# A change to a kernel

A Trainium2 kernel in Tile. Each change is traced through the code before it is run; then its result is given, and at the end why.

## The inputs

From the reference program:

~~~python
D_MODEL = 1024
BATCH = 1
SEQ = 512
DEPTH = 1
CHUNK = 64
N_META = 16
EPS = 1e-6
D_MIX = D_MODEL
M_HEADS = 4
M_HEAD_DIM = (D_MIX // 2) // M_HEADS
M_WIDTH = M_HEADS * M_HEAD_DIM
CONV_W = 4
F_HEADS = 8
F_HEAD_DIM = (D_MIX - M_WIDTH) // F_HEADS
F_WIDTH = F_HEADS * F_HEAD_DIM
Q_BLOCK = 128
PROJ_SIZES = (M_WIDTH, M_WIDTH, M_WIDTH, M_WIDTH, M_HEADS, M_HEADS, F_WIDTH, F_WIDTH, F_WIDTH, F_HEADS)
PROJ_DIM = 4 * M_WIDTH + 2 * M_HEADS + 3 * F_WIDTH + F_HEADS
PEER_HEADS = 8
N_KEYS = 128
N_EXPERTS = N_KEYS * N_KEYS
PEER_TOPK = 16
PEER_QDIM = 256
PEER_HALF = PEER_QDIM // 2
PEER_TOKEN_BLOCK = 128
D_FF = 2816
FOURIER_GROUPS = 8
FOURIER_GROUP_DIM = 64
D_FOURIER = FOURIER_GROUPS * FOURIER_GROUP_DIM
D_SCONV = 512
SCONV_WIDTH = 3
DN_HEADS = 4
DN_HEAD_DIM = 128
D_DN = DN_HEADS * DN_HEAD_DIM
DN_CONV_WIDTH = 3
N_BRANCH = 3
PROJ_SIZES_2 = (D_FOURIER, 3 * D_SCONV, 3 * D_DN, D_DN, 2 * DN_HEADS, 2 * DN_HEADS, N_BRANCH * D_MODEL)
def setup_inputs(seed=0):
    out = dict(first_inputs(seed))
    for name, value in second_inputs(seed + 1).items():
        if name != "x":
            out[name + "_2"] = value
    return out
def setup_inputs(seed=0):
    import zlib
    import numpy as np
    out = dict(_drawn_inputs(seed))
    spreads = {}
    factors = {'b_igate': 8.0,
     'm_out_norm': 4.64,
     'f_q_norm': 8.0,
     'f_k_norm': 8.0,
     'norm_ffn': 5.503,
     'dn_norm_2': 4.165}
    for name, (base, spread) in spreads.items():
        noise = np.random.default_rng([zlib.crc32(name.encode()), seed]).standard_normal(out[name].shape)
        drawn = base * np.exp(spread * noise) if base else spread * noise
        out[name] = __import__('jax').numpy.asarray(drawn.astype(out[name].dtype))
    for name, factor in factors.items():
        out[name] = (out[name] * factor).astype(out[name].dtype)
    return out
~~~

## The kernel

This version passes the check below. Parts that the changes do not touch are left out, as marked.

~~~python
from contextlib import ExitStack
from functools import partial
import numpy as np
import concourse.bass as bass
import concourse.tile as tile
from concourse import mybir
from concourse._compat import with_exitstack
import concourse._compat as _compat
def _quiet(msg, *args, **kwargs):
    pass
_compat.warn_once_per_call_stack = _quiet
_compat.log.warn_once_per_call_stack = _quiet
# ... lines 13 to 17 left out
FR = mybir.dt.float32r
# ... lines 19 to 23 left out
OP = mybir.AluOpType
AX = mybir.AxisListType
PSUM = bass.MemoryType.PSUM
DRAM = bass.MemoryType.DRAM
D = 1024
KD = 8
SEQ = 512
META = 16
T = SEQ + META
# ... lines 33 to 35 left out
def halves(n):
    return ((0, 0, n // 2), (1, n // 2, n // 2))
def cuts(n):
    return [(c, min(128, n - c)) for c in range(0, n, 128)]
ORDER = (0, 1, 2, 5, 3, 6, 4, 7)
# ... lines 41 to 44 left out
        self.tc, self.pin = tc, False
# ... lines 46 to 49 left out
    def transpose(self, *a, **k):
        return self._run(self.tc.nc.tensor.transpose(*a, **k))
class Kern:
    def __init__(self, ctx, tc, a, out):
# ... lines 54 to 58 left out
        self.ident = c.tile([128, 128], F32, name="ident")
# ... lines 60 to 65 left out
        self.wp = ctx.enter_context(tc.tile_pool(name="wp", bufs=1))
        self.hdram = ctx.enter_context(tc.tile_pool(name="hdram", bufs=1, space=DRAM))
        self.open_h()
    def xtiles(self, n):
        return [[self.xp.tile([128, n], FR, name="%s%d" % (p, k), tag="%s%d" % (p, k)) for k in range(KD)]
                for p in ("xh", "xl")]
    def open_h(self, load=None):
        self.hpool = ExitStack()
        p = self.hpool.enter_context(self.tc.tile_pool(name="hp", bufs=1, side="right", reuse_waits="tile"))
# ... lines 75 to 87 left out
    def col(self, name, j=0):
        o = COLS[name][0] + j
        return self.cols[:, o:o + 1]
    def unit(self, src, n=1024, low="v"):
        nc = self.nc
        raw = self.wp.tile([128, 1024], F32, name="wr", bufs=3)
        wh = self.wp.tile([128, 1024], FR, name="wh", bufs=4)
        wl = self.wp.tile([128, 1024], FR, name="wl", bufs=4)
        nc.sync.dma_start(raw[:, :n], src)
        e = nc.vector if low == "v" else nc.gpsimd
        for x in (nc.scalar.activation(wh[:, :n], raw[:, :n], AF.Copy),
                  e.tensor_tensor(wl[:, :n], raw[:, :n], wh[:, :n].bitcast(F32), op=OP.subtract)):
            if x.ins.engine in self.held:
                self.tc.add_manual_dep(x.ins, self.held[x.ins.engine], mybir.DependencyInfo(
                    mybir.DependencyClass.NoSync, mybir.DependencyReason.DATA), reason="behind the start of a layer")
        return wh, wl
    def hold(self, e):
        self.held[e] = next(i.name for i in reversed(self.nc.cur_bb.bb.instructions) if i.engine == e)
    def mm3(self, out, wh, wl, xh, xl, first, last):
        t = self.pe
        return [t.matmul(out, wh, xh, start=first, stop=False), t.matmul(out, wh, xl, start=False, stop=False),
                t.matmul(out, wl, xh, start=False, stop=last)]
    def lin(self, ps, w, x, halves, nk, first=True, last=True, k0=0, m=128):
        wh, wl = w
        xh, xl = x
# ... lines 113 to 120 left out
    def lins(self, jobs, x, order):
        t = self.pe
        def step(sweep, i, j, n, k):
            for ps, w, halves in jobs:
                m = w[i].shape[1] // KD
                for hb, c0, c in halves:
                    t.matmul(ps[hb][:, :c], w[i][:, k * m:k * m + m], x[j][k][:, c0:c0 + c],
                             start=sweep == 0 and n == 0, stop=sweep == 2 and n == KD - 1)
        return [partial(step, sweep, i, j, n, k) for sweep, (i, j) in enumerate(((0, 0), (1, 0), (0, 1)))
                for n, k in enumerate(order)]
# ... lines 131 to 141 left out
        for _ in range(3):
# ... lines 143 to 151 left out
    def spread(self, ps, col, n):
        self.pe.transpose(ps[:, :n], col.to_broadcast([n, 128]), self.ident[:n, :n])
    def sumsq(self, pool, tag, tiles, n):
        nc = self.nc
        accs = []
        for i, x in enumerate(tiles):
            sq = pool.tile([128, n], F32, name="sq", tag=tag)
            nc.scalar.activation(sq, x, AF.Square)
            if i < 2:
                accs.append(sq)
            else:
                j = i % 3 // 2
                (nc.vector, nc.gpsimd)[j].tensor_tensor(accs[j], accs[j], sq, op=OP.add)
        return accs
    def split(self, dst_h, dst_l, src, g=None, parts="hl"):
        nc = self.nc
        if "h" in parts:
            nc.scalar.activation(dst_h, src, AF.Copy, scale=1.0 if g is None else g)
        if "l" in parts:
            if g is None:
                nc.vector.tensor_tensor(dst_l, src, dst_h.bitcast(F32), op=OP.subtract)
            else:
                nc.vector.scalar_tensor_tensor(dst_l, src, g, dst_h.bitcast(F32), op0=OP.mult, op1=OP.subtract)
    def block1(self):
        nc, tc, a = self.nc, self.tc, self.a
        v, s, t, gp = nc.vector, nc.scalar, self.pe, nc.gpsimd
        with ExitStack() as ctx:
            pool = lambda n, b=1, **k: ctx.enter_context(tc.tile_pool(name=n, bufs=b, reuse_waits="tile", **k))
            B = pool("b1")
            W2 = pool("b1w", 2)
            WA = pool("b1wa", 5)
            WB = pool("b1wb", 6)
            mm = pool("b1mm", 2, space=PSUM)
            at = pool("b1at", 4, space=PSUM)
            two = lambda x: x.rearrange("p (a b) -> p a b", a=2)
# ... lines 187 to 193 left out
            ws = []
# ... lines 195 to 203 left out
            first = [mm.tile([128, 2, 512], F32, name="mm") for _ in range(2)]
            accs = self.sumsq(WA, "ta", [x[:, k] for k in range(KD)], T)
            r = self.norm_rows(B, at, "at", accs, STILES)
            R = B.tile([128, T], F32, name="R")
# ... lines 208 to 275 left out
                ps = mm.tile([128, 2, 512], F32, name="mm")
# ... lines 277 to 303 left out
            t.transpose(ps0[:16, :META], frv[:META, 0], self.ident[:META, :META])
            frh = WA.tile([16, T], FR, name="frh", tag="ta")
            frl = WA.tile([16, T], FR, name="frl", tag="ta")
            self.split(frh[:, META:], frl[:, META:], ps[:16])
            self.split(frh[:, :META], frl[:, :META], ps0[:16, :META])
            for i in range(4):
                for hb, c0, n in HALVES:
# ... lines 311 to 314 left out
                    v.scalar_tensor_tensor(kc, kc, self.col("f_k_norm"), ps[:, :n], op0=OP.mult, op1=OP.mult)
# ... lines 316 to 318 left out
                v.scalar_tensor_tensor(fq[:, i], fq[:, i], self.col("f_q_norm"), ps, op0=OP.mult, op1=OP.mult)
            def tm(u0, tiles, evac):
                us = [self.unit(a["w1t"][u0 + i]) for i in range(4)]
                for j in tiles:
                    c0, n = STILES[j]
                    ps = mm.tile([128, 2, 512], F32, name="mm")
                    for k in range(KD):
                        wh, wl = (w[:, (k % 2) * 512:(k % 2) * 512 + 512] for w in us[k // 2])
                        self.mm3(ps[:n, 0], xh[k][:, c0:c0 + n], xl[k][:, c0:c0 + n], wh, wl,
# ... lines 328 to 330 left out
            tm(0, range(5), lambda j, n, ps: s.activation(vf[:n, j], ps, AF.Copy, scale=r[:n, j:j + 1]))
            def fox(h):
                i, P = h // 2, slice(64 * (h % 2), 64 * (h % 2) + 64)
# ... lines 334 to 337 left out
                for j in range(1, 5):
                    c0 = STILES[j][0]
                    q = fq[P, i, c0 - META:c0 - META + 128]
                    p = WB.tile([128, T], F32, name="p", tag="tb")
# ... lines 342 to 360 left out
                    for jj in range(1, j + 1):
                        t.transpose(tp[:, 128 * jj - 128:128 * jj], p[:, STILES[jj][0]:STILES[jj][0] + 128], self.ident)
                    t.transpose(pm[:META, 128 * j - 128:128 * j], p[:, :META], self.ident)
# ... lines 364 to 366 left out
                    else:
                        s.activation(pT, tp[:, :128 * j], AF.Copy)
# ... lines 369 to 373 left out
                for j in range(4):
                    vs = slice(64 * h, 64 * h + 64)
# ... lines 376 to 383 left out
            mkk, mq = self.h[:, :4], self.h[:, 4:, :SEQ]
            for u in range(8):
# ... lines 386 to 388 left out
                v.tensor_tensor(two(z[:, 4:]), ps[:, :, :264], R2, op=OP.mult)
                isq, i = u >= 4, u % 4
                o0, n = (META, SEQ) if isq else (0, T)
                f = 4 * i if isq else 16 + 4 * i
                y = WA.tile([128, T], F32, name="cy", tag="ta")
                v.tensor_scalar(y[:, :n], z[:, 1 + o0:1 + o0 + n], self.col("conv_qk", f), None, op0=OP.mult)
                for w in range(1, 4):
                    v.scalar_tensor_tensor(y[:, :n], z[:, 1 + w + o0:1 + w + o0 + n], self.col("conv_qk", f + w),
# ... lines 397 to 400 left out
            tm(4, range(5), lambda j, n, ps: s.activation(
                vm[:n, j, :, :128], ps.rearrange("p (h d) -> p h d", h=4), AF.Copy, scale=r[:n, j:j + 1]))
            hss = B.tile([128, 4, 4], F32, name="hss")
            ym = B.tile([128, 4, 512], F32, name="ym", tag="fk")
            def mlstm(h):
# ... lines 406 to 408 left out
                bmr = WB.tile([128, 512], F32, name="bmr", tag="tb")
                s.activation(bmr, ps, AF.Copy)
                bmd = WB.tile([128, 4, 128], F32, name="bmd", tag="tb")
# ... lines 412 to 414 left out
                for j, (c0, n) in enumerate(STILES):
                    t0 = max(c0 - META, 0)
                    N = 512 - t0
                    S = at.tile([128, 512], F32, name="at")
                    t.matmul(S[:n, :N], mkk[:, h, c0:c0 + n], mq[:, h, t0:], start=True, stop=True)
                    e = WB.tile([128, 512], F32, name="e", tag="tb")
# ... lines 421 to 459 left out
            yh, yl = self.xtiles(SEQ)
            def out_of(y, f, k):
                ps = at.tile([128, 512], F32, name="at")
                for j in range(4):
                    t.transpose(ps[:, j * 128:(j + 1) * 128], y[:, j, 128 * f:128 * f + 128], self.ident)
                self.split(yh[k], yl[k], ps)
            for f in range(4):
                out_of(yf, f, 4 + f)
            hms = B.tile([128, 16], F32, name="hms")
            v.tensor_scalar(hms, hss.rearrange("p a b -> p (a b)"), 1.0 / 128, EPS, op0=OP.mult, op1=OP.add)
            hr = self.rsqrt(B, hms, 16, tag="hr")
            for h in range(4):
                for j in range(4):
                    yv = ym[:, j, 128 * h:128 * h + 128]
# ... lines 474 to 488 stand in the diff
        self.token_sums(ps, accs, tiles)
        nt = len(tiles)
        ms = pool.tile([128, nt], F32, name=name + "ms")
        full = [j for j in range(nt) if tiles[j][1] == 128]
        for j in range(nt):
            n = tiles[j][1]
            if n < 128:
                v.memset(ms[:, j:j + 1], 1.0)
                v.tensor_scalar(ms[:n, j:j + 1], ps[:n, j:j + 1], 1.0 / D, EPS, op0=OP.mult, op1=OP.add)
# ... lines 498 to 512 stand in the diff
            dram = ctx.enter_context(tc.tile_pool(name="pd", bufs=1, space=DRAM))
            GB = 4
            TG = 32
            Hd = [dram.tile([128, GB, NT], F32, name="hd%d" % i) for i in range(NA // GB)]
# ... lines 517 to 523 stand in the diff
            hd3 = Z.tile([128, 128], F32, name="hd3")
            rows = {n: a[n].rearrange("a b d -> (a b) d") for n in ("u", "v")}
            got = []
            done = [0]
            def own(after):
                n = len(got)
                e, sl = ("u", "v")[n // 128], n % 128
                got.append(Z.tile([128, D], F32, name="row", bufs=AHEAD + 2))
                ld = gp.indirect_dma_start(out=got[n], out_offset=None, in_=rows[e],
                                           in_offset=bass.IndirectOffsetOnAxis(ap=ids[:, sl:sl + 1], axis=0))
                behind(ld, after)
                if n >= AHEAD:
# ... lines 536 to 539 left out
            def use(after):
# ... lines 541 to 543 left out
                row = got[n]
                if e == "u":
                    x = v.tensor_tensor_reduce(row, row, xtok, 1.0, 0.0, OP.mult, OP.add, hd3[:, sl:sl + 1])
                    if sl == 127:
                        s.activation(hd3, hd3, AF.Gelu)
                        v.tensor_tensor(hd3, hd3, gate3, op=OP.mult)
                elif sl == 0:
                    x = v.tensor_scalar(xtok, row, hd3[:, 0:1], None, op0=OP.mult)
                else:
                    x = v.scalar_tensor_tensor(xtok, row, hd3[:, sl:sl + 1], xtok, op0=OP.mult, op1=OP.add)
                behind(x, after)
            with ExitStack() as c1:
                pool1 = lambda n, b=1, **k: c1.enter_context(tc.tile_pool(name=n, bufs=b, reuse_waits="tile", **k))
                Q = pool1("pq")
                Q2 = pool1("pq2", 2)
                QT = pool1("pqt", 4)
# ... lines 560 to 578 stand in the diff
                gp.iota(iota_a, pattern=[[1, 16], [0, 128]], base=0, channel_multiplier=0,
                        allow_small_or_imprecise_dtypes=True)
                iota_k = Q.tile([128, 128, 4], F16, name="iota_k")
                gp.iota(iota_k, pattern=[[1, 128], [0, 4]], base=0, channel_multiplier=0,
                        allow_small_or_imprecise_dtypes=True)
                val = [Q.tile([128, 16, 16], F32, name="val%d" % j) for j in range(4)]
                idx = [Q.tile([128, 16, 16], U32, name="idx%d" % j) for j in range(4)]
                def dense(w, n):
                    ps = hp.tile([128, 512], F32, name="hp")
                    for k in range(KD):
                        last = self.mm3(ps[:, :n], w[0][:, k * 128:k * 128 + 128], w[1][:, k * 128:k * 128 + 128],
                                        xh[k][:, :n], xl[k][:, :n], k == 0, k == KD - 1)
                        if k == 0:
                            run[:] = last[:1]
                    run.append(last[2])
                    return ps[:, :n]
# ... lines 595 to 598 left out
                        behind(first, tail[0])
                    tail[:] = [last]
                filled = [0]
                def fill(n):
                    for i in range(filled[0], min(filled[0] + n, NA)):
                        ps = dense(self.unit(a["uT"][i], low="p"), NT)
                        follow(*run)
                        g = QT.tile([128, 512], F32, name="gl", tag="t2")
                        s.activation(g[:, :NT], ps, AF.Gelu)
                        nc.scalar.dma_start(Hd[i // GB][:, i % GB], g[:, :NT])
                        filled[0] += 1
# ... lines 610 to 616 stand in the diff
                    for j in range(4):
                        t.matmul(ss[:, j * 128:j * 128 + 128], q[:, j * 128:j * 128 + 128], kt, start=True, stop=True)
                    sc = QT.tile([128, 4, 128], F32, name="sc", tag="t2")
                    s.activation(sc.rearrange("p a b -> p (a b)"), ss, AF.Copy)
                    for j in range(4):
                        row = sc[:, j]
                        v.max(val[j][:, u, 0:8], row)
                        v.max_index(idx[j][:, u, 0:8], val[j][:, u, 0:8], row)
                        rw = Q2.tile([128, 128], F32, name="rw")
                        v.match_replace(rw, val[j][:, u, 0:8], row, -3e38)
                        v.max(val[j][:, u, 8:16], rw)
                        v.max_index(idx[j][:, u, 8:16], val[j][:, u, 8:16], rw)
                def pick(j):
                    cand = QB.tile([128, 8, 16, 16], F32, name="cand", tag="big", bufs=1)
# ... lines 631 to 633 left out
                    for h in range(8):
                        gp.tensor_tensor(cand[:, h], vv[:, h, 0][:, :, None].to_broadcast([128, 16, 16]),
                                        vv[:, h, 1][:, None, :].to_broadcast([128, 16, 16]), op=OP.add)
                        row = cand[:, h].rearrange("p a b -> p (a b)")
                        v.max(top[:, h, 0:8], row)
                        v.max_index(pos[:, h, 0:8], top[:, h, 0:8], row)
                        rw = Q2.tile([128, 256], F32, name="rw2")
                        v.match_replace(rw, top[:, h, 0:8], row, -3e38)
# ... lines 642 to 664 left out
                    for c in range(2):
                        ep = QB.tile([128, 2, 16, 128], BF, name="ep", tag="big", bufs=1)
# ... lines 667 to 677 left out
                    ps = sp.tile([128, 512], F32, name="sp")
                    fill(PF if j else P0)
                    first = t.transpose(ps[:, 256:384], gate, self.ident)
                    for c in range(2):
                        last = t.transpose(ps[:, c * 128:c * 128 + 128], rowsT[:, c], self.ident)
# ... lines 683 to 691 left out
                def gates(j, slot, gt):
                    for part in range(128 // TG):
                        G = QG.tile([128, 128, TG], F32, name="G")
                        for t0 in range(0, TG, 8):
# ... lines 696 to 703 left out
                            last = v.tensor_tensor(oh[:, 3], oh[:, 1], b(gt[:, 1]), op=OP.mult)
                            n = 16 * j + o // 8
                            fill(IF * (n + 1) // 48 - IF * n // 48 + (n == 0))
                            for g in range(2):
                                ps = gpp.tile([128, 4, 128], F32, name="gpp")
# ... lines 709 to 711 left out
                                s.activation(G[:, :, t0 + 4 * g:t0 + 4 * g + 4], ps.rearrange("p t i -> p i t"),
                                             AF.Copy, scale=1.0 / 32768)
                            step = 16 * j + o // 8 + 1
                            while len(got) < EARLY * step // (16 * ND):
# ... lines 716 to 720 left out
                fill(NA)
            with ExitStack() as c2:
                pool2 = lambda n, b=1, **k: c2.enter_context(tc.tile_pool(name=n, bufs=b, reuse_waits="tile", **k))
                E = pool2("px", 1)
# ... lines 725 to 728 left out
                def group(i):
                    gi = i // GB
                    if gi not in groups:
                        g = E.tile([128, NT // TG, GB, TG], F32, name="gi", bufs=4)
# ... lines 733 to 735 left out
                        if i < NA:
                            hg = E.tile([128, GB, NT], F32, name="hg", bufs=2)
# ... lines 738 to 740 left out
                def hidden(i):
                    hd = (Z if i - NA < 4 else E).tile([128, NT], F32, name="hd", bufs=4)
                    s.activation(hd, dense(self.unit(a["uT"][i], low="p"), NT), AF.Gelu)
                    return hd
                def weigh(i, hd):
                    g, hg = group(i)
                    if i < NA:
                        hd = hg[:, i % GB]
                    hv = hd.rearrange("p (a b) -> p a b", b=TG)
                    last = v.tensor_tensor(hv, hv, g[:, :, i % GB], op=OP.mult)
                    wh = E.tile([128, NT], FR, name="eh", bufs=6)
                    wl = E.tile([128, NT], FR, name="el", bufs=6)
                    self.split(wh, wl, hd)
                    return wh, wl, last
                def apply(i, w, first, last):
                    wh, wl, _ = w
                    vh, vl = self.unit(a["v"][i], low="p" if i < NA else "v")
                    for j in range(ND):
                        c = slice(128 * j, 128 * j + 128)
                        for n, (p, q) in enumerate(((wh, vh), (wh, vl), (wl, vh))):
# ... lines 761 to 764 left out
                order = sorted(range(NB), key=lambda i: ((i + 0.5) / NA if i < NA else
                                                         (i - NA - LEAD + 0.5) / (NB - NA - LEAD)))
                hds = [hidden(i) for i in order[:LEAD]]
                DEEP = 3
                ws = []
                spent, total = 0, NB + NB - NA
                for n in range(NB + DEEP):
                    if n < NB:
                        if n >= LEAD:
                            hds.append(hidden(order[n]) if order[n] >= NA else None)
                        ws.append(weigh(order[n], hds[n]))
                        spent += order[n] >= NA
                    if n == NB // 2:
                        self.load_h(parked)
# ... lines 779 to 785 stand in the diff
                yt = []
                for j in range(ND):
                    y = Z.tile([128, D], F32, name="row", bufs=AHEAD + 2)
                    s.activation(y[:, :512], out[j][0], AF.Copy)
                    v.tensor_copy(y[:, 512:], out[j][1])
                    yt.append(y)
                for d in range(KD):
                    ps = hp.tile([128, 512], F32, name="hp")
                    for j, y in enumerate(yt + [xtok]):
                        t.transpose(ps[:, 128 * j:128 * j + 128], y[:, 128 * d:128 * d + 128], self.ident)
                    hx = self.h[:, d, META:]
                    v.tensor_tensor(hx, hx, ps, op=OP.add)
    def rep_rows(self, out, psum, tag, r, tiles, f=1.0):
        while tiles:
# ... lines 800 to 802 left out
            for j, (c, n) in enumerate(now):
                self.spread(ps[:, c - o:], r[:n, j:j + 1], n)
            e = now[-1][0] + now[-1][1]
            self.nc.scalar.activation(out[:, o:e], ps[:, :e - o], AF.Copy, scale=f)
            tiles, r = tiles[len(now):], r[:, len(now):]
    def pre(self, pool, small, psum, tag, gain, c0, jobs, carry):
        n = T - c0
        xh, xl = self.xtiles(n)
        R = pool.tile([128, n], F32, name="R")
        def split(sp, ks, parts="hl"):
            _, a, w = sp
            for k in ks:
                self.split(xh[k][:, a:a + w], xl[k][:, a:a + w], self.h[:, k, c0 + a:c0 + a + w],
                           self.col("norm_gains_2", gain * 8 + k), parts)
        def norm(sp):
            _, a, w = sp
            acc = self.sumsq(small, "t2", [self.h[:, k, c0 + a:c0 + a + w] for k in ORDER], w)
            r = self.norm_rows(pool, psum, tag, acc, cuts(w), "n%d" % a)
            yield
            self.rep_rows(R[:, a:a + w], psum, tag, r, cuts(w))
            yield
        def steps(spans):
            return self.lins([(ps, w, spans) for ps, w in jobs], (xh, xl), ORDER)
        def run(xs):
            for x in xs:
                x()
        if not carry:
            split((0, 0, n), ORDER)
            for _ in norm((0, 0, n)):
                pass
            run(steps(halves(n)))
            return xh, xl, R
        last, post = carry
        tails = post(psum, tag)
        one, two = halves(n)
        n1, n2 = norm(one), norm(two)
        s1, s2 = steps([one]), steps([two])
        self.pe.pin = True
        split(one, ORDER[:4])
        split(one, ORDER[4:], "h")
        run(s1[:3])
        next(tails)
        run(s1[3:13])
        next(tails)
        last.close()
        split(two, ORDER)
        split(one, ORDER[4:], "l")
        run(s1[13:18])
        self.hold(mybir.EngineType.Activation)
        next(n1)
        run(s1[18:20] + s2[:8] + s1[20:] + s2[8:14])
        next(n2)
        self.hold(mybir.EngineType.DVE)
        run(s2[14:])
        next(n1)
        next(n2)
        self.pe.pin = False
        return xh, xl, R
    def post(self, small, y, accs, f, c0, a, w, psum, tag):
        nc = self.nc
        r = self.norm_rows(small, psum, tag, accs, cuts(w))
        yield
        R = small.tile([128, w], F32, name="R2")
        self.rep_rows(R, psum, tag, r, cuts(w), f)
        for k in ORDER:
            e = nc.gpsimd if k in SIDE else nc.vector
            yk, hk = y[k][:, a:a + w], self.h[:, k, c0 + a:c0 + a + w]
            e.tensor_tensor(yk, yk, R, op=OP.mult)
            e.tensor_tensor(hk, hk, yk, op=OP.add)
        yield
    def open_carry(self):
        c = ExitStack()
        return c, c.enter_context(self.tc.tile_pool(name="cy", bufs=1, side="right", reuse_waits="tile"))
    def ffn(self, wi, wo, g0, c0, carry=None, out=False):
# ... lines 877 to 882 left out
        LATE = 2
        NK = 22
        with ExitStack() as ctx:
            pool = lambda n, b=1, **k: ctx.enter_context(tc.tile_pool(name=n, bufs=b, reuse_waits="tile", **k))
            B = pool("f")
            S = pool("fs", 3)
            mm = pool("fm", 3, space=PSUM)
            at = pool("fa", 2, space=PSUM)
            got = [mm.tile([128, 2, 512], F32, name="fm") for _ in range(3)]
            jobs = [([ps[:, 0], ps[:, 1]], self.unit(a[wi][u], low="p")) for ps, u in zip(got, (0, NK, 1))]
            xh, xl, R = self.pre(B, S, at, "fa", g0, c0, jobs, carry)
# ... lines 894 to 897 left out
            def hidden(u):
                if got:
                    return got.pop(0), 2
                ps = mm.tile([128, 2, 512], F32, name="fm")
                low = "p" if early and early.pop() else "v"
                self.lin(ps, self.unit(a[wi][u], low=low), (xh, xl), spans, KD)
                return ps, nb
            for m in range(NK):
# ... lines 906 to 908 left out
                u = S.tile([128, n], F32, name="u", tag="t2")
                v.tensor_tensor(cut(u, ka), pa[:, :ka, :n // ka], cut(R, ka), op=OP.mult)
                s.activation(u, u, AF.Silu)
                nc.gpsimd.tensor_tensor(u, u, R, op=OP.mult)
                v.tensor_tensor(cut(u, kb), pb[:, :kb, :n // kb], cut(u, kb), op=OP.mult)
                self.split(gh[m], gl[m], u)
            last, C = self.open_carry()
            y = [(self.xp if m in ORDER[4:] else C).tile([128, n], F32, name="y%d" % m, tag="xl%d" % m)
                 for m in range(KD)]
            acc = C.tile([128, n], F32, name="acc")
            def second(m, ps, spans):
                for k0 in range(0, NK, 8):
                    nk = min(8, NK - k0)
                    w = self.unit(a[wo][m][:, k0 * 128:(k0 + nk) * 128], nk * 128)
                    self.lin(ps, w, (gh, gl), spans, nk, first=k0 == 0, last=k0 + nk == NK, k0=k0)
                c = slice(spans[0][1], spans[-1][1] + spans[-1][2])
# ... lines 925 to 930 left out
                else:
                    sq = S.tile([128, n], F32, name="sq", tag="t2") if m else acc
                    s.activation(cut(sq), src, AF.Square)
                    if m:
                        v.tensor_tensor(acc[:, c], acc[:, c], sq[:, c], op=OP.add)
                s.activation(cut(y[m]), src, AF.Copy, scale=self.col("norm_gains_2", g0 * 8 + 8 + m))
                return sq
            for m in range(KD - LATE):
                second(m, mm.tile([128, 2, 512], F32, name="fm"), spans)
            late = [(m, mm.tile([128, 2, 512], F32, name="fm")) for m in range(KD - LATE, KD)]
            for span in halves(n):
                for m, ps in late:
                    sq = second(m, ps, (span,))
                _, a0, w = span
                post = partial(self.post, C, y, [acc[:, a0:a0 + w], sq], 0.5, c0, a0, w)
                if out or a0 == 0:
                    for _ in post(at, "fa"):
# ... lines 948 to 954 left out
    def mixer(self, carry):
        nc, tc, a = self.nc, self.tc, self.a
        v, s, t, gp = nc.vector, nc.scalar, self.pe, nc.gpsimd
        with ExitStack() as ctx:
            pool = lambda n, b=1, **k: ctx.enter_context(tc.tile_pool(name=n, bufs=b, reuse_waits="tile", **k))
            B = pool("m")
            S = pool("ms", 5)
            dram = ctx.enter_context(tc.tile_pool(name="md", bufs=1, space=DRAM))
            mm = pool("mm", 2, space=PSUM)
# ... lines 964 to 966 left out
                ps = mm.tile([128, 2, 512], F32, name="mm")
# ... lines 968 to 975 left out
            def branch(b, y, mg):
                yh, yl = y
                for m in range(KD):
                    sg = S.tile([128, 512], F32, name="sg", tag="t2")
                    nc.sync.dma_start(sg, sgd[:, 8 * b + m])
                    ps = mm.tile([128, 2, 512], F32, name="mm")
                    wh, wl = self.unit(a["w2b"][b * 8 + m], 512)
# ... lines 983 to 995 left out
            with ExitStack() as c2:
                pool2 = lambda n, b=1, **k: c2.enter_context(tc.tile_pool(name=n, bufs=b, reuse_waits="tile", **k))
                pg = [at.tile([128, 512], F32, name="mt") for _ in range(2)]
                first = [mm.tile([128, 2, 512], F32, name="mm") for _ in range(2)]
                ws = [self.unit(a["w2in"][u], low="p") for u in (16, 17)]
# ... lines 1001 to 1003 left out
                xh, xl, R = self.pre(B, S, at, "mt", 2, 0, jobs, carry)
# ... lines 1005 to 1013 left out
                ps = at.tile([128, 512], F32, name="mt")
# ... lines 1015 to 1052 left out
                ps = at.tile([128, 512], F32, name="mt")
# ... lines 1054 to 1077 left out
                pq = at.tile([128, 512], F32, name="mt")
                pqv = pq[:, :40].rearrange("p (j c) -> p j c", j=5)
                for u in range(12):
# ... lines 1081 to 1101 left out
                    else:
                        s.activation(y, y, AF.Silu)
                        pt = at.tile([128, 512], F32, name="mt")
                        for j in range(4):
                            t.transpose(pt[:, 128 * j:128 * j + 128], y[:, META + 128 * j:META + 128 * j + 128], self.ident)
                        pt0 = at.tile([128, 512], F32, name="mt")
# ... lines 1108 to 1119 left out
                    ps = at.tile([128, 512], F32, name="mt")
# ... lines 1121 to 1125 left out
                        p0 = at.tile([128, 512], F32, name="mt")
                        self.spread(p0, rqv[:META, 0, u:u + 1], META)
                        v.tensor_tensor(kf[:, h, :META], kf[:, h, :META], p0[:, :META], op=OP.mult)
                def late():
# ... lines 1130 to 1142 left out
                def prep(d, j):
# ... lines 1144 to 1149 left out
                    pt = lambda: h4(at.tile([128, 512], F32, name="mt"))
# ... lines 1151 to 1164 left out
                    E = nw("E", 1)
# ... lines 1166 to 1198 left out
                    while b < n:
                        half = lambda x, odd: x.rearrange("p h (g o b) -> p h g o b", o=2, b=b)[:, :, :, odd]
                        flat = lambda x: x.rearrange("p h (g b) -> p h g b", b=b)
# ... lines 1202 to 1224 left out
                    U = new("U", 2)
                    s.activation(U[P], pu[P], AF.Copy)
                    W = None
                    first = (d == 0 and j == 0) or (d == 1 and j == 4)
                    if not first:
                        pw = pt()
                        for h in range(4):
                            t.matmul(pw[:, h, :n], kb[P, h], V[:, h], start=True, stop=True)
                        W = new("W", 2)
                        s.activation(W[:, :, :n], pw[:, :, :n], AF.Copy)
                    return kd, at_, U, W
                state = [None, None]
                def step(d, j, kd, at_, U, W):
                    c0, n = STILES[j]
                    P = slice(0, n)
                    tq = slice(c0 - META, c0 - META + n)
                    pt = lambda: h4(at.tile([128, 512], F32, name="mt"))
                    Sm = state[d]
                    if Sm is not None:
                        p = pt()
                        for h in range(4):
                            t.matmul(p[P, h], W[:, h, :n], Sm[:, h], start=True, stop=True)
                        v.tensor_tensor(U[P], U[P], p[P], op=OP.subtract)
                    if j:
                        o = h4(oa[:, j - 1])
                        p = pt()
                        for h in range(4):
                            t.matmul(p[:, h], at_[:, h], U[:, h], start=True, stop=True)
                        if started[j]:
                            v.tensor_tensor(o, o, p, op=OP.add)
                        else:
                            s.activation(o, p, AF.Copy)
                        started[j] = True
                        if Sm is not None:
                            p = pt()
                            for h in range(4):
                                t.matmul(p[:, h], qf[:, h, tq], Sm[:, h], start=True, stop=True)
                            for h in range(4):
                                v.scalar_tensor_tensor(o[:, h], p[:, h], ex[:, j, 0, 4 * d + h:4 * d + h + 1], o[:, h],
                                                       op0=OP.mult, op1=OP.add)
                    if (d == 0 and j == 4) or (d == 1 and j == 1):
                        return
                    p = pt()
                    for h in range(4):
                        t.matmul(p[:, h], kd[P, h], U[P, h], start=True, stop=True)
                    Sn = Sm if Sm is not None else N.tile([128, 4, 128], F32, name="S%d" % d)
                    if Sm is None:
                        s.activation(Sn, p, AF.Copy)
                    else:
                        for h in range(4):
                            v.scalar_tensor_tensor(Sn[:, h], Sm[:, h], ex[:, j, 2, 4 * d + h:4 * d + h + 1], p[:, h],
                                                   op0=OP.mult, op1=OP.add)
                    state[d] = Sn
                step(0, 0, *prep(0, 0))
                for i in range(4):
                    x0 = prep(0, 1 + i)
                    x1 = prep(1, 4 - i)
                    step(0, 1 + i, *x0)
                    step(1, 4 - i, *x1)
                late()
# ... lines 1285 to 1294 left out
                for h in range(4):
                    ps = at.tile([128, 512], F32, name="mt")
                    for j in range(4):
                        t.transpose(ps[:, 128 * j:128 * j + 128], oa[:, j, 128 * h:128 * h + 128], self.ident)
                    z = S.tile([128, 512], F32, name="zz", tag="t2")
                    nc.sync.dma_start(z, zd[:, h])
                    v.scalar_tensor_tensor(z, ps, self.col("dn_norm_2"), z, op0=OP.mult, op1=OP.mult)
                    self.split(yh_d[:, h], yl_d[:, h], z)
# ... lines 1303 to 1305 left out
            with ExitStack() as c1:
                pool1 = lambda n, b=1, **k: c1.enter_context(tc.tile_pool(name=n, bufs=b, reuse_waits="tile", **k))
                F = pool1("ff")
# ... lines 1309 to 1311 left out
                yh = F.tile([128, 4, 512], FR, name="yh")
                yl = F.tile([128, 4, 512], FR, name="yl")
                uc = []
                for i in range(4):
                    ps = proj(i, FULL)
                    u = S.tile([128, T], F32, name="uf", tag="t2")
# ... lines 1318 to 1320 left out
                    self.split(uh, ul, u)
                    ch = F.tile([128, 5, 256], FR, name="ch", bufs=4)
                    cl = F.tile([128, 5, 256], FR, name="cl", bufs=4)
                    for j, (c0, n) in enumerate(STILES):
                        p2 = at.tile([128, 512], F32, name="mt")
                        self.mm3(p2[:n, :256], uh[:, c0:c0 + n], ul[:, c0:c0 + n], dft[:, 0], dft[:, 1], True, True)
                        self.split(ch[:n, j], cl[:n, j], p2[:n, :256])
                    uc.append((ch, cl))
                pss = [at.tile([128, 512], F32, name="mt") for _ in range(4)]
                for st, (j, cc) in enumerate([(j, cc) for j in range(5) for cc in range(2)]):
                    n = STILES[j][1]
                    dl = F2.tile([128, 2, 512], FR, name="dl", bufs=3)
                    gp.dma_start(dl[:n], a["c_dftl"][st, :n])
                    for q in range(4):
                        ch, cl = uc[q]
                        f = slice(128 * cc, 128 * cc + 128)
                        self.mm3(pss[q], ch[:n, j, f], cl[:n, j, f], dl[:n, 0], dl[:n, 1], st == 0, st == 9)
                for q in range(4):
                    self.split(yh[:, q], yl[:, q], pss[q])
                branch(0, (yh, yl), mg)
                yh = F.tile([128, 4, 512], FR, name="yh")
                yl = F.tile([128, 4, 512], FR, name="yl")
                for i in range(4):
                    pc = proj(8 + i, FULL)
                    c = S.tile([128, T], F32, name="c", tag="t2")
# ... lines 1346 to 1352 left out
                    y = S.tile([128, 512], F32, name="y", tag="t2")
                    w = lambda q: self.col("sconv_w_2", 3 * i + q)
# ... lines 1355 to 1360 left out
                    self.split(yh[:, i], yl[:, i], y)
                branch(1, (yh, yl), mg)
            mx = pool("mx")
            X = [[mx.tile([128, 512], FR, name="m%s%d" % (p, k)) for k in range(KD)] for p in "hl"]
            for k in range(KD):
                self.split(X[0][k], X[1][k], mg[k])
# ... lines 1367 to 1369 left out
            acc = C.tile([128, 512], F32, name="acc")
            LATE = 4
            def last(m, a0, w):
                ps = mm.tile([128, 2, 512], F32, name="mm")
                self.lin(ps, self.unit(a["w2o"][m]), X, ((0, a0, w),), KD)
                c = slice(a0, a0 + w)
                sq = C.tile([128, w], F32, name="sq") if m == KD - 1 else S.tile([128, w], F32, name="sq", tag="t2")
                s.activation(sq if m else acc, ps[:, 0, :w], AF.Square)
                if 0 < m < KD - 1:
                    v.tensor_tensor(acc[:, c], acc[:, c], sq, op=OP.add)
                s.activation(y[m][:, c], ps[:, 0, :w], AF.Copy, scale=self.col("norm_gains_2", 24 + m))
                return sq
            for m in range(KD - LATE):
                last(m, 0, SEQ)
            for _, a0, w in halves(SEQ):
                for m in range(KD - LATE, KD):
                    sq = last(m, a0, w)
                post = partial(self.post, C, y, [acc[:, a0:a0 + w], sq], 1.0, META, a0, w)
                if a0 == 0:
                    for _ in post(at, "mt"):
                        pass
        return end, post
    def block2(self):
        for k in range(KD):
            self.nc.sync.dma_start(self.h[:, k, :META], self.a["meta2"][:, k])
        carry = self.ffn("w2a_i", "w2a_o", 0, 0)
        carry = self.mixer(carry)
        self.ffn("w2b_i", "w2b_o", 4, META, carry, out=True)
    def store(self):
        for k in range(KD):
            self.nc.sync.dma_start(self.out[:, k], self.h[:, k, META:])
        self.hpool.close()
# ... lines 1402 to 1410 stand in the diff
    else:
        K.store()
COLS = {}
def _cols(parts):
    out, o = [], 0
    for name, arr in parts:
        n, p = arr.shape
        COLS[name] = (o, n)
        o += n
        out.append(np.pad(arr, ((0, 0), (0, 128 - p))).T)
    return np.ascontiguousarray(np.concatenate(out, axis=1))
# ... lines 1422 to 1427 left out
def layout(i):
# ... lines 1429 to 1432 left out
    A["xT"] = np.ascontiguousarray(xx.T.reshape(8, 128, T).transpose(1, 0, 2))
# ... lines 1434 to 1436 left out
    A["w1g"] = np.ascontiguousarray(np.concatenate([c(2052, 4), c(3592, 8), np.zeros((D, 20), f), c(2048, 4)], axis=1)
                                    .reshape(8, 128, 36).transpose(1, 0, 2)).reshape(128, 288)
    A["w1t"] = np.concatenate([_wide(c(3080, 512)), _wide(c(1024, 512)), _wide(c(1536, 512))])
    A["wo1"] = _units(g["w_out"][0])
    A["m_out_norm"] = g["m_out_norm"][0]
    A["pq"] = _units(g["peer_query"][0])
# ... lines 1443 to 1473 left out
    for j, (c0, n) in enumerate(STILES):
# ... lines 1475 to 1480 left out
    big = lambda keep, x: np.where(keep, f(0), f(x))
# ... lines 1482 to 1490 left out
    cols = [
# ... lines 1492 to 1496 left out
        ("norm_ffn", g["norm_ffn"][0].reshape(8, 128)),
# ... lines 1498 to 1515 left out
def kernel(**inputs):
# ... lines 1517 to 1524 left out
    out = nc.dram_tensor("out_0_dram", (128, KD, SEQ), F32, kind="ExternalOutput").ap()
# ... lines 1526 to 1528 left out
    got = np.asarray(r.results[0]["out_0_dram"])
    return np.ascontiguousarray(got.transpose(1, 0, 2).reshape(D, SEQ).T)[None]
~~~

## The check

Each version is built for the chip and then run in the instruction-level simulator with its race detector on. The run must end, and the outputs must be finite and agree with the reference within bounds. A version can fail by a data race, a semaphore race, a deadlock, NaN or inf, wrong values, a read of memory that it has not written, or a refusal by the build. The simulator fills memory that was never written with NaN and refuses most reads of bytes that still belong to an earlier tile. Tile gives a tile its slot at its first write; tiles of one tag take their slots in the order in which the code first writes them, while other ready work may be reordered; a deadlock over slots is found when the kernel is built.

## Change 1, to the kernel above

~~~diff
--- before.py
+++ after.py
@@ -474,15 +474,7 @@
                     v.scalar_tensor_tensor(yv, yv, hr[:, 4 * j + h:4 * j + h + 1], og[:, j, 128 * h:128 * h + 128],
                                            op0=OP.mult, op1=OP.mult)
                 out_of(ym, h, h)
-            for mt in range(KD):
-                ps = mm.tile([128, 2, 512], F32, name="mm")
-                xr = WB.tile([128, 512], F32, name="xr", tag="tb")
-                nc.sync.dma_start(xr, a["xT"][:, mt, META:])
-                wh, wl = self.unit(a["wo1"][mt])
-                for n_, k in enumerate([4, 5, 6, 7, 0, 1, 2, 3]):
-                    self.mm3(ps[:, 0], wh[:, k * 128:k * 128 + 128], wl[:, k * 128:k * 128 + 128],
-                             yh[k], yl[k], n_ == 0, n_ == 7)
-                v.tensor_tensor(self.h[:, mt, META:], xr, ps[:, 0], op=OP.add)
+        return yh, yl
     def norm_rows(self, pool, ps_pool, ps_tag, accs, tiles, name="n"):
         v = self.nc.vector
         ps = ps_pool.tile([128, 512], F32, name=ps_tag)
@@ -498,15 +490,16 @@
         f = slice(full[0], full[-1] + 1)
         v.tensor_scalar(ms[:, f], ps[:, f], 1.0 / D, EPS, op0=OP.mult, op1=OP.add)
         return self.rsqrt(pool, ms, nt, tag=name + "r")
-    def peer(self):
+    def peer(self, y):
         nc, tc, a = self.nc, self.tc, self.a
         v, s, t, gp = nc.vector, nc.scalar, self.pe, nc.gpsimd
         NB = 128
         ND = 3
         NT = 128 * ND
-        NA = 60
+        NA = 64
         P0, PF, IF = 13, 0, 48
-        EARLY = 32
+        EARLY = 40
+        REST = 8
         AHEAD = 4
         with ExitStack() as ctx:
             pool = lambda n, b=1, **k: ctx.enter_context(tc.tile_pool(name=n, bufs=b, reuse_waits="tile", **k))
@@ -517,7 +510,6 @@
             Gd = dram.tile([NT // TG, 128, 128, TG], F32, name="gd")
             Z = pool("pz")
             hp = pool("peh", 2, space=PSUM)
-            xh, xl = self.xtiles(SEQ)
             xtok = Z.tile([128, D], F32, name="xtok")
             ids = Z.tile([128, 128], I32, name="ids")
             gate3 = Z.tile([128, 128], F32, name="gate3")
@@ -560,19 +552,94 @@
                 QB = pool1("pqb", 2)
                 sp = pool1("psp", 2, space=PSUM)
                 gpp = pool1("pgp", 4, space=PSUM)
-                acc = self.sumsq(QT, "t2", [self.h[:, k, META:] for k in range(KD)], 512)
-                r = self.norm_rows(Q, sp, "sp", acc, cuts(SEQ))
-                ps = sp.tile([128, 512], F32, name="sp")
-                for j in range(4):
-                    self.spread(ps[:, j * 128:], r[:, j:j + 1], 128)
-                for k in range(KD):
-                    xn = QT.tile([128, 512], F32, name="pxn", tag="t2")
-                    v.scalar_tensor_tensor(xn, self.h[:, k, META:], self.col("norm_ffn", k), ps,
+                flat = lambda x: x.rearrange("p a b -> p (a b)")
+                one, two = halves(SEQ)
+                FEAT = (4, 5, 6, 7, 0, 1, 2, 3)
+                def project(mt, w, sp_, ks=FEAT):
+                    ps = wps[mt]
+                    c = slice(sp_[1], sp_[1] + sp_[2])
+                    def step(k):
+                        self.mm3(ps[:, :sp_[2]], w[0][:, k * 128:k * 128 + 128], w[1][:, k * 128:k * 128 + 128],
+                                 y[0][k][:, c], y[1][k][:, c], k == FEAT[0], k == FEAT[-1])
+                    return [partial(step, k) for k in FEAT]
+                def add(mt, sp_):
+                    v.tensor_tensor(self.h[:, mt, META + sp_[1]:META + sp_[1] + sp_[2]],
+                                    xr[mt][:, sp_[1]:sp_[1] + sp_[2]], wps[mt][:, :sp_[2]], op=OP.add)
+                def norm(sp_):
+                    c = slice(META + sp_[1], META + sp_[1] + sp_[2])
+                    acc = self.sumsq(QT, "t2", [self.h[:, k, c] for k in range(KD)], sp_[2])
+                    r = self.norm_rows(Q, sp, "sp", acc, cuts(sp_[2]), "n%d" % sp_[1])
+                    yield
+                    ps = sp.tile([128, 512], F32, name="sp")
+                    for j in range(2):
+                        self.spread(ps[:, j * 128:], r[:, j:j + 1], 128)
+                    yield ps
+                def scaled(k, sp_, R):
+                    xn = QT.tile([128, 256], F32, name="pxn", tag="t2")
+                    c = slice(sp_[1], sp_[1] + sp_[2])
+                    v.scalar_tensor_tensor(xn, self.h[:, k, META:][:, c], self.col("norm_ffn", k), R[:, :256],
                                            op0=OP.mult, op1=OP.mult)
-                    self.split(xh[k], xl[k], xn)
-                    pt = gpp.tile([128, 4, 128], F32, name="gpp")
-                    t.transpose(pt[:, 0], xn[:, NT:], self.ident)
-                    s.activation(xtok[:, 128 * k:128 * k + 128], pt[:, 0], AF.Copy)
+                    self.split(xh[k][:, c], xl[k][:, c], xn)
+                    return xn
+                def query(u, sp_):
+                    c = slice(sp_[1], sp_[1] + sp_[2])
+                    for x in self.lins([([pq[u][:, c]], pw[u], ((0, sp_[1], sp_[2]),))], (xh, xl), FEAT):
+                        x()
+                wps, xr = {}, {}
+                LATE = 3
+                for mt in range(KD):
+                    xr[mt] = Z.tile([128, D], F32, name="row", bufs=AHEAD + 2)
+                    nc.sync.dma_start(xr[mt][:, :SEQ], a["xT"][:, mt, META:])
+                    w = self.unit(a["wo1"][mt])
+                    if mt < KD - LATE:
+                        wps[mt] = hp.tile([128, 512], F32, name="hp")
+                        for x in project(mt, w, (0, 0, SEQ)):
+                            x()
+                        add(mt, (0, 0, SEQ))
+                    else:
+                        wps[mt] = flat(gpp.tile([128, 4, 128], F32, name="gpp"))
+                        for x in project(mt, w, one):
+                            x()
+                        add(mt, one)
+                        wps[mt] = w
+                late = range(KD - LATE, KD)
+                ws = {mt: wps[mt] for mt in late}
+                for mt in late:
+                    wps[mt] = flat(gpp.tile([128, 4, 128], F32, name="gpp"))
+                steps = [x for xs in zip(*[project(mt, ws[mt], two) for mt in late]) for x in xs]
+                n1, n2 = norm(one), norm(two)
+                self.pe.pin = True
+                for x in steps[:8]:
+                    x()
+                next(n1)
+                for x in steps[8:15]:
+                    x()
+                R = next(n1)
+                for x in steps[15:]:
+                    x()
+                xh, xl = self.xtiles(SEQ)
+                for k in FEAT:
+                    scaled(k, one, R)
+                for mt in late:
+                    add(mt, two)
+                pw = [self.unit(a["pq"][u], low="p") for u in range(4)]
+                pq = [flat(gpp.tile([128, 4, 128], F32, name="gpp")) for u in range(4)]
+                query(0, one)
+                next(n2)
+                query(1, one)
+                query(2, one)
+                R = next(n2)
+                query(3, one)
+                for k in FEAT:
+                    xn = scaled(k, two, R)
+                    pt = hp.tile([128, 512], F32, name="hp")
+                    t.transpose(pt[:, :128], xn[:, 128:], self.ident)
+                    s.activation(xtok[:, 128 * k:128 * k + 128], pt[:, :128], AF.Copy)
+                    if k == FEAT[3]:
+                        query(0, two)
+                for u in range(1, 4):
+                    query(u, two)
+                self.pe.pin = False
                 parked = self.park_h()
                 QG = pool1("pqg", 2)
                 iota_a = Q.tile([128, 16, 128], BF, name="iota_a")
@@ -610,7 +677,7 @@
                 for u in range(16):
                     kt = Q2.tile([128, 128], F32, name="keys")
                     nc.sync.dma_start(kt, a["keysT"][:, u])
-                    ps = dense(self.unit(a["pq"][u], low="p"), SEQ)
+                    ps = pq[u] if u < 4 else dense(self.unit(a["pq"][u], low="p"), SEQ)
                     q = QT.tile([128, 512], F32, name="q", tag="t2")
                     s.activation(q, ps, AF.Copy)
                     ss = sp.tile([128, 512], F32, name="sp")
@@ -779,7 +846,7 @@
                     if n >= DEEP:
                         apply(order[n - DEEP], ws[n - DEEP], n == DEEP, n == NB + DEEP - 1)
                         spent += 1
-                    while len(got) < EARLY + (256 - EARLY) * spent // total:
+                    while len(got) < EARLY + (256 - EARLY) * max(0, spent - REST) // (total - REST):
                         own(ws[-1][2])
                 while done[0] < 256:
                     use(ws[-1][2])
@@ -1402,9 +1469,9 @@
 @with_exitstack
 def tile_kernel(ctx: ExitStack, tc: tile.TileContext, a, out, stop=99):
     K = Kern(ctx, tc, a, out)
-    K.block1()
+    y = K.block1()
     if stop >= 2:
-        K.peer()
+        K.peer(y)
     if stop >= 3:
         K.block2()
         K.hpool.close()
~~~

### Trace

1. Hunks in order.
   - `block1`: the output projection loop goes, along with its `mm` PSUM tiles, `xr` tiles and the write of `self.h[:, mt, META:]`. It now returns `yh, yl`.
   - `peer` constants: `NA` 64, `EARLY` 40, new `REST` 8.
   - `peer` set-up: `xh, xl = self.xtiles(SEQ)` moves later.
   - Large hunk: projection, norm, scaling and the first four query units run over two 256-token halves. It uses tags `hp` (2), `gpp` (4), `sp` (2), `t2` (4), `row` (6), `wh`/`wl` (4).
   - Key loop: `pq[u]` replaces `dense` for `u < 4`.
   - Pacing of `own` uses `REST`.
   - `tile_kernel` hands `y` to `peer`.

2. Does `y` survive `block1`? `xtiles` allocates from `self.xp`, which does not belong to the `ExitStack` of `block1`. All eight `yh[k]`, `yl[k]` are written by `out_of` at k = 4..7 and 0..3. Every `project` step is issued before `xh, xl = self.xtiles(SEQ)`. With one slot per tag, the first `xh` write therefore waits only on earlier instructions, so this closes.

3. Projection, `mt` = 0: `xr[0]` takes a `row` slot, `wps[0]` an `hp` bank, 8 steps of three matmuls fill 512 columns, and `add` reads one PSUM and one SBUF operand on VectorE, which is legal. At `mt` = 2 the `hp` tile reuses bank 0 after `add(0)`. At `mt` = 6 the seventh `row` tile reuses the slot of `xr[0]`, whose last reader is also `add(0)`. `xr[5]`, `xr[6]`, `xr[7]` live until the second `add`, and later `row` tiles come after it.

4. Late tiles, `mt` = 5, 6, 7: three `gpp` tiles hold half one and are released by `add(mt, one)`. Then three more take half two, and four `pq` follow. That is 10 first writes over 4 banks. `pq[0]` takes the bank that the three half-two tiles leave free, and `pq[1]` to `pq[3]` need `add(mt, two)`, which is issued earlier. The three kept weight pairs hold three slots and one free slot serves `pw[0]`; `pw[1]` to `pw[3]` wait for `steps`, already issued. No cycle of slots appears.

5. Values of the late half: `project` captures `ps = wps[mt]` when called, after the new tiles are assigned, and weights come from `ws`. Both `project` and `add` use columns 0:256 of the half tile. The 24 steps split as 8, 7, 9, none dropped.

6. Norm: `next(n1)` follows `add(mt, one)` for all `mt`, and `next(n2)` follows `add(mt, two)`. So `sumsq` reads written `h` columns. `sp` sees four tiles over two banks: row sums, R one, row sums, R two. R two reuses the bank of R one, last read by `scaled(k, one, R)`, issued earlier. `t2` holds two accumulators plus two working tiles, enough for 4.

7. Half one of the queries: `for k in FEAT: scaled(k, one, R)` writes `xh[k][:, 0:256]` and `xl[k][:, 0:256]` for all eight k. `query(0, one)` to `query(3, one)` read columns 0:256 of those. Closed.

8. Is a second `start` in the same `pq` bank harmful? The Trainium skill's PSUM page says that `first_mm` clears bits of the whole bank on the written quadrants, not data. Half one of a `pq[u]` is finished before half two starts, so its sums stay.

9. Half two. Is every feature ready when `query(0, two)` is issued? The loop is `for k in FEAT`, with `FEAT = (4, 5, 6, 7, 0, 1, 2, 3)`.
   - Trip 1, k = 4: `scaled` writes columns 256:512 of `xh[4]`, `xl[4]`.
   - Trips 2 and 3 do the same for k = 5 and 6.
   - Trip 4, k = 7 = `FEAT[3]`: after its `scaled` and transpose, `query(0, two)` runs.
   `query` takes no subset of features: it calls every step of `self.lins(..., FEAT)`, and `lins` builds 3 sweeps of 8 k.
   - Sweep 0, n = 0..3, reads `xh[4..7][:, 256:512]`, written.
   - Sweep 0, n = 4, k = 0 reads `xh[0][:, 256:512]`. Its only writer is `scaled(0, two, R)` in trip 5, later in the code.

10. Could something still put the writer first? `step` issues `t.matmul` immediately when `x()` is called; the partial is not deferred. Tile takes dependences from the traced access order, so the later `scaled(0, two, R)` is a write after this read and must follow it. Half one wrote only 0:256 of `xh[0]`. No earlier line writes columns 256:512 under that tile. The same holds for k = 1, 2, 3 and for `xl` in sweep 2. The bytes either hold the earlier tile of tag `xh0` (the `yh[0]` data) or were never written, depending on the slot count, whose line is left out. Either case is the same kind of fault.

11. Correct neighbours: `query(1, two)` to `query(3, two)` stand after the loop and read finished features. Transposes use `xn[:, 128:]`, tokens 384..511, as `NT` = 384 requires.

12. Pacing: `total` = 128 + 64 = 192, so at `spent` = 192 the bound is 40 + 216·184/184 = 256. `NA` = 64 gives 16 `Hd` tiles of 4 units. These close. The third argument `pq[u]` for `u < 4` is a 512-column view, matching the copy into `q`.

13. Ranking: no slot cycle or illegal operand was found that the build would meet earlier. The read in step 9 is fixed by code order, hence certain on any schedule. The forecast is a refused read at the first matmul of `query(0, two)` with k = 0, before any wrong value could reach the output comparison.

Verdict before the run: it reads memory that it has not written, or goes out of bounds (chance of passing: 3 in 100).

### Result

The version read memory that it had not written, or went out of bounds.

~~~text
RuntimeError: Attempt to read data for sbuf tensor xh0_3353 (id: 416) accessed memory that's potentially conflicting with
  - xh0_2799 (line 70, id: 346)
~~~

## Trying a fix

Step 9 already found this. xh0_3353 (id 416) is the new xh[0] that query(0, two) reads too early; xh0_2799 (id 346, line 70) is the earlier tile, likely yh[0]. The query must take finished features only, with its remaining steps after the loop.

~~~diff
--- before.py
+++ after.py
@@ -582,8 +582,9 @@
                     self.split(xh[k][:, c], xl[k][:, c], xn)
                     return xn
-                def query(u, sp_):
+                def query(u, sp_, ks=FEAT):
                     c = slice(sp_[1], sp_[1] + sp_[2])
-                    for x in self.lins([([pq[u][:, c]], pw[u], ((0, sp_[1], sp_[2]),))], (xh, xl), FEAT):
-                        x()
+                    for n, x in enumerate(self.lins([([pq[u][:, c]], pw[u], ((0, sp_[1], sp_[2]),))], (xh, xl), FEAT)):
+                        if FEAT[n % KD] in ks:
+                            x()
                 wps, xr = {}, {}
                 LATE = 3
@@ -637,5 +638,6 @@
                     s.activation(xtok[:, 128 * k:128 * k + 128], pt[:, :128], AF.Copy)
                     if k == FEAT[3]:
-                        query(0, two)
+                        query(0, two, FEAT[:4])
+                query(0, two, FEAT[4:])
                 for u in range(1, 4):
                     query(u, two)
~~~

The loop now issues 12 of the 24 steps, on features 4 to 7, all written by then; the other 12 follow the loop. The start flag stays on the first step and the stop flag on the last, and nothing else starts a group in that bank between them. Only the order of the sum changes. The remaining risk is a hidden fault in the slots, the SBUF space or the new pacing; none shows in the printed lines. Chance of passing: 84 in 100.

The patched version passed the check.

The run confirms that no read that the simulator refuses is left and that the outputs agree with the reference; the patched version was not run on a chip. The patch cures the fault and keeps the early start: 12 steps run inside the loop, and the 12 on features 0 to 3 follow it. It gives up the sweep-by-sweep order of the sum for this half. The printed code shows no other place to mend. "likely yh[0]" is a guess at left-out lines.

## Why change 1 failed

The deciding rule is in the statement of the check: most reads of bytes that still belong to an earlier tile are refused, this matmul's among them. It goes by bytes, so a write of one column range of a tile does not cover another. Before the change, the loop over `range(KD)` split all 512 columns of every feature before `dense` made the first query.

A chip would be harmed too (not run): by code order the matmul multiplies old data, likely that of `yh`, into half two of `pq[0]`, and nothing would raise an error.

The trace in hindsight. The forecast was right, and by the true cause. Steps 9 and 10 decided it and hold; the patched version, which changes only when those steps of `query(0, two)` are issued, passes.

The message settles the doubt left open in step 10: the bytes belonged to an earlier `xh0`. Step 13's "before any wrong value" agrees with the refusal.

Step 1 says too much of the projection: only `mt` = 5, 6 and 7 run over two halves, while `mt` = 0 to 4 take all 512 columns at once, as step 3 has it for `mt` = 0. Step 12's "third argument" is a slip, since `pq[u]` becomes `ps`, the second operand of `s.activation(q, ps, AF.Copy)`. Step 2's "does not belong to the `ExitStack` of `block1`" and step 10's slot count rested on the left-out line that makes `self.xp`.

To carry over. When a loop over features gains a consumer at a middle trip, list every feature and column range that the consumer reads and find the trip that writes each; a helper that takes no subset reads them all.
